# A change to a kernel

A Trainium2 kernel in raw Bass for eight cores. Each change is traced through the code before it is run; then its result is given, and at the end why.

## The inputs

From the reference program:

~~~python
D_MODEL = 2048
BATCH = 16
SEQ = 256
DEPTH = 1
DEC_BATCH = 4
DEC_SEQ = 2048
PAST_LEN = 256
GRID_W = 64
ATT_HEAD_DIM = 64
V_HEAD_DIM = 2 * ATT_HEAD_DIM
ATT_WIDTH = D_MODEL // 2
N_ATT_HEADS = ATT_WIDTH // V_HEAD_DIM
QK_WIDTH = N_ATT_HEADS * 2 * ATT_HEAD_DIM
SGU_WIDTH = D_MODEL // 2
SGU_GROUP_DIM = 128
N_SGU_GROUPS = SGU_WIDTH // SGU_GROUP_DIM
CHUNK = 128
MIX_WIDTH = ATT_WIDTH + SGU_WIDTH
IN_WIDTH = 2 * QK_WIDTH + ATT_WIDTH + 2 * SGU_WIDTH
D_FF = 4 * D_MODEL
Q_BLOCK = 128
ROPE_BASE = 10000.0
EPS = 1e-6
kernel_name = "hybrid_diffattn_sgu_dit_step"
def setup_inputs(seed: int = 0) -> dict:
    key = jax.random.key(seed)
    ks = jax.random.split(key, 24)
    f32 = jnp.float32
    nrm = lambda k, s, sc: jax.random.normal(k, s, f32) * sc
    L, D = DEPTH, D_MODEL
    return {
        "x_prompt": nrm(ks[0], (BATCH, SEQ, D), 1.0),
        "x_sample": nrm(ks[1], (DEC_BATCH, DEC_SEQ, D), 1.0),
        "cache_k": nrm(ks[2], (DEC_BATCH, L, PAST_LEN, N_ATT_HEADS, 2, ATT_HEAD_DIM), 1.0),
        "cache_v": nrm(ks[3], (DEC_BATCH, L, PAST_LEN, N_ATT_HEADS, V_HEAD_DIM), 1.0),
        "c": nrm(ks[4], (DEC_BATCH, D), 1.0),
        "c_ctx": nrm(ks[5], (D,), 1.0),
        "w_ada": nrm(ks[6], (L, D, 6 * D), 0.5 * D ** -0.5),
        "b_ada": nrm(ks[7], (L, 6 * D), 0.02),
        "norm1_w": 1.0 + nrm(ks[8], (L, D), 0.02),
        "norm2_w": 1.0 + nrm(ks[9], (L, D), 0.02),
        "w_in": nrm(ks[10], (L, D, IN_WIDTH), D ** -0.5),
        "q_norm_w": 1.0 + nrm(ks[11], (L, ATT_HEAD_DIM), 0.02),
        "k_norm_w": 1.0 + nrm(ks[12], (L, ATT_HEAD_DIM), 0.02),
        "lambda_q1": nrm(ks[13], (L, ATT_HEAD_DIM), 0.1),
        "lambda_k1": nrm(ks[14], (L, ATT_HEAD_DIM), 0.1),
        "lambda_q2": nrm(ks[15], (L, ATT_HEAD_DIM), 0.1),
        "lambda_k2": nrm(ks[16], (L, ATT_HEAD_DIM), 0.1),
        "subln_w": 1.0 + nrm(ks[17], (L, V_HEAD_DIM), 0.02),
        "sgu_norm_w": 1.0 + nrm(ks[18], (L, SGU_WIDTH), 0.02),
        "w_s": nrm(ks[19], (L, N_SGU_GROUPS, CHUNK, CHUNK), CHUNK ** -0.5),
        "b_s": 1.0 + nrm(ks[20], (L, N_SGU_GROUPS, CHUNK), 0.01),
        "w_o": nrm(ks[21], (L, MIX_WIDTH, D), MIX_WIDTH ** -0.5),
        "w_ff1": nrm(ks[22], (L, D, D_FF), D ** -0.5),
        "w_ff2": nrm(ks[23], (L, D_FF, D), D_FF ** -0.5),
    }
~~~

## The kernel

This version passes the check below. Parts that the changes do not touch are left out, as marked.

~~~python
import math
import numpy as np
import concourse.bass as bass
import concourse.mybir as mybir
from concourse.bass_utils import run_bass_kernel_spmd
F32 = mybir.dt.float32
BF16 = mybir.dt.bfloat16
AF = mybir.ActivationFunctionType
ALU = mybir.AluOpType
AX = mybir.AxisListType
D = 2048
NCORES = 8
# ... lines 13 to 42 left out
def flat(ap):
    n = len(ap.shape)
    if n == 2:
        return ap
    names = "abcd"[:n - 1]
    return ap.rearrange("p %s -> p (%s)" % (" ".join(names), " ".join(names)))
OWN = (0, 4, 6, 2, 8, 10)
LATE = (12, 14, 16, 18)
G0, G1, G2 = (0, 2), (4, 6), (8, 10)
BLOCK0 = {g: [(k, t) for k in (("v", 0), ("k", 0), ("q", 0)) for t in ts] for g, ts in enumerate((G0, G1, G2))}
BLOCK0[1] += [(("v", 1), t) for t in G0 + G1]
BLOCK0[2] += [(("v", 1), t) for t in G2]
BLOCK = ([(("k", 0), t) for t in (4, 6, 8, 10, 0, 2)] + [(("v", 0), t) for t in (4, 6, 8, 10)] + [(("v", 1), t) for t in (4, 6, 8, 10)]
         + [(("v", 0), t) for t in (0, 2)] + [(("v", 1), t) for t in (0, 2)] + [(("q", 0), t) for t in (4, 6, 0, 2, 8, 10)])
KEPT = [(("v", 0), t) for t in (4, 6, 8, 10)] + [(("v", 1), t) for t in (4, 6, 8, 10)] + [(("v", 0), t) for t in (0, 2)]
KEPT += [(("v", 1), t) for t in (0, 2)] + [(("k", 0), t) for t in (4, 6, 8, 10, 0, 2)] + [(("q", 0), t) for t in (4, 6, 0, 2, 8, 10)]
KINDS = [("k", 1), ("q", 1)] + [(k, p) for p in (2, 3) for k in "kqv"]
FILL = []
for _k in KINDS:
    FILL += [(_k, t) for t in OWN + (() if _k[0] == "q" else LATE)]
GATES = [(0, 4), (0, 6), (0, 8), (0, 10), (1, 4), (1, 6), (1, 8), (1, 10), (0, 0), (0, 2), (1, 0), (1, 2)]
GATES += [(nb, t) for nb in (2, 3) for t in (4, 6, 8, 10, 0, 2)]
FILL += [(("g", nb), t) for nb, t in GATES]
WKINDS = KINDS + [("g", nb) for nb in range(4)]
LASTU = {k: max(i for i, u in enumerate(FILL) if u[0] == k) for k in WKINDS}
FIRSTU = {k: min(i for i, u in enumerate(FILL) if u[0] == k) for k in WKINDS}
NSLOT, NPAIR, PRE = 152, 38, 3
def ended(m0, m1):
    return [n for n in range(len(FILL)) if m0 < 32 * n + 32 <= m1]
ITEMS = []
for _h in range(2):
    for _q, _ks in [(0, (0, 1)), (256, (2, 3))] + [(512 + 256 * i, range(4, 22)) for i in range(4)]:
        _ks = list(_ks)
        ITEMS += [(_h, _q, kt, kt == _ks[0], kt == _ks[-1]) for kt in _ks]
def burst(s):
    p, i = divmod(s, NPAIR)
    return p, ITEMS[4 * i:4 * i + 4]
def parts(s):
    its = burst(s)[1]
    cut = [j for j in range(1, 4) if its[j][3]]
    j = cut[0] if cut else 4
    return range(0, j), range(j, 4)
def qblocks(s, js):
    p, its = burst(s)
    return [(2 * p + its[j][0], its[j][1]) for j in js if its[j][4]]
def meets(s):
    return 0 < s <= NSLOT and bool(parts(s - 1)[1])
FILL_ENDS = [32 * PRE]
for _s in range(NSLOT):
    FILL_ENDS.append(FILL_ENDS[-1] + (32 if meets(_s) and _s not in (1, 20) or _s == 95 else 16))
FILL_ENDS.append(32 * len(FILL))
def fill_end(s):
    return FILL_ENDS[s]
def ended_in(s):
    return ended(fill_end(s), fill_end(s + 1)) if 0 <= s <= NSLOT else []
ADA_TILE, ADA_COLS = 6, 24
TILE_SLOT, COLS_SLOT, ADA_UNIT = {}, {}, {}
for _s in range(4, NSLOT - 1):
    _u, _r = divmod(fill_end(_s), 32)
    _a = len(ADA_UNIT)
    _free = not qblocks(_s - 2, range(4)) and not qblocks(_s - 1, range(4))
    if _r == 0 and fill_end(_s + 2) == 32 * _u + 32 and _a < 24 and _free:
        TILE_SLOT[_s], COLS_SLOT[_s + 1], ADA_UNIT[_a] = _a, (_a, _u), _u
assert len(ADA_UNIT) == 24
UNIT_ADA = {u: a for a, u in ADA_UNIT.items()}
KQ = [(("k", 0), t) for t in (4, 6, 8, 10, 0, 2)]
# ... lines 109 to 117 stand in the diff
NKR = 8
QB = [(2 * p + h, q) for p in range(4) for h in range(2) for q in (0, 256, 512, 768, 1024, 1280)]
QPOS = {b: n for n, b in enumerate(QB)}
UORD = (6, 7, 0, 1, 2, 3, 4, 5)
UUNITS = [(gi, tb) for gi in UORD for tb in range(3)]
MIX_AFTER = {n: range(0) if n < 9 else range(min(2 * (n - 9), n - 1), min(2 * (n - 8), n)) if n < 23 else range(22, 24) for n in range(24)}
assert [m for n in range(24) for m in MIX_AFTER[n]] == list(range(24))
FOLD = 3
def ff1_order(rd):
    if rd:
        return [(j, f, tb) for j in range(4) for f in range(2) for tb in range(3)]
    seq = [(j, f, tb) for j in (0, 1) for f in range(2) for tb in (0, 1)] + [(j, f, 2) for j in (0, 1) for f in range(2)]
    return seq + [(j, f, tb) for j in (2, 3) for f in range(2) for tb in range(3)]
WF = [x for rd in range(8) for x in [("1", rd, j) for j in range(4)] + [("2", rd, j) for j in range(4)]]
def build_program(table):
    nc = bass.Bass("TRN2", target_bir_lowering=False)
    sig = lambda name: Signal(nc, name, table)
    sigs = lambda name, n: [Signal(nc, "%s%d" % (name, i), table) for i in range(n)]
    def din(name, shape):
        return nc.dram_tensor(name, list(shape), F32, kind="ExternalInput").ap()
    def dout(name, shape):
        return nc.dram_tensor(name, list(shape), F32, kind="ExternalOutput").ap()
    xp = din("xp", [512, D]); xs = din("xs", [2048, D])
    ck = din("ck", [256, 1024]); cv = din("cv", [256, 1024])
    cT = din("cT", [128, 16, 2])
    wa0 = din("wa0", [8, 128, 8192]); wa1 = din("wa1", [32, 128, 4096])
    bcol = din("bcol", [128, 4, 16, 2]); brow = din("brow", [16, 8, 64])
    nwc = din("nwc", [128, 2, 16, 2])
    wqkv = din("wqkv", [12, 128, 4096])
    wg = din("wg", [4, 128, 4096]); wu = din("wu", [8, 128, 2048]); wo = din("wo", [4, 128, 8192])
    wf1 = din("wf1", [32, 128, 4096]); wf2 = din("wf2", [32, 128, 4096])
    qkw = din("qkw", [128, 4, 64]); lamv = din("lamv", [128, 4, 64])
    sublnw = din("sublnw", [128, 128]); sgunw = din("sgunw", [128, 8])
    wsT = din("wsT", [128, 1024]); bsb = din("bsb", [128, 1024])
    ident = din("ident", [128, 128]); selsum = din("selsum", [128, 2]); selrow = din("selrow", [128, 4, 8])
    rcos = din("rcos", [128, 16, 32]); rsin = din("rsin", [128, 16, 32])
    yp = dout("yp", [512, D]); ys = dout("ys", [1024, D]); sk = dout("sk", [512, 1024]); sv = dout("sv", [512, 1024])
    gsc = nc.dram_tensor("gsc", [2, 2, D], F32).ap()
    attd = nc.dram_tensor("attd", [12, 128, 8, 128], BF16).ap()
    x1d = nc.dram_tensor("x1d", [12, 128, D], F32).ap()
    def xrows(tt):
        return xp[tt * 128:(tt + 1) * 128, :] if tt < 4 else xs[(tt - 4) * 128:(tt - 3) * 128, :]
    def yrows(tt):
        return yp[tt * 128:(tt + 1) * 128, :] if tt < 4 else ys[(tt - 4) * 128:(tt - 3) * 128, :]
    def sb(name, shape, dt, off):
        return nc.alloc_sbuf_tensor_at(name, list(shape), dt, offset=SB + off)[:]
    PS = nc.alloc_psum_tensor("ps", [128, 4096], F32)[:]
    PSB = PS.bitcast(BF16)
    def bank(j):
        return PS[:, j * 512:(j + 1) * 512]
    def bank16(j):
        return PSB[:, j * 1024:(j + 1) * 1024]
    at = [0]
    def const(name, shape, dt=F32):
        size = int(np.prod(shape[1:])) * (2 if dt == BF16 else 4)
        a = sb(name, shape, dt, at[0])
        at[0] += (size + 31) // 32 * 32
        return a
    identb = const("identb", [128, 128], BF16)
    scT = const("scT", [128, 16, 32], BF16)
    A1 = const("A1", [128, 16, 2]); S1 = const("S1", [128, 16, 2])
    A2 = const("A2", [128, 16, 2]); S2 = const("S2", [128, 16, 2])
    nw_t = const("nw_t", [128, 2, 16, 2]); bcol_t = const("bcol_t", [128, 4, 16, 2])
    sel_t = const("sel_t", [128, 2]); subw = const("subw", [128, 128]); sgw = const("sgw", [128, 8])
    qkw_t = const("qkw_t", [128, 4, 64])
    neglam = const("neglam", [128, 1]); epsc = const("epsc", [128, 1])
# ... lines 184 to 298 left out
    def tensor_program(pe):
# ... lines 300 to 349 left out
            k, t0 = u
            gate.wait_ge(moded, ("h", b, t0 // 4))
            if k == ("q", 0):
                gate.wait_ge(l_wsl[b % 2], b)
            else:
                gate.wait_ge(l_w0[W0[k], b], 0)
            j = nb[0] % 5
            nb[0] += 1
            open_bank(j, drained, ("b", b, u))
            for i in range(2):
                for kc in range(4 * b, 4 * b + 4):
                    last = mm(bank(j)[:, i * 256:(i + 1) * 256], hts(kc, t0 + i), w0(k, b, kc), kc == 4 * b, kc == 4 * b + 3)
            last.then_inc(full.sem, full.tick(("b", b, u)))
        def late_unit(k, t0):
            j = nb[0] % 5
            nb[0] += 1
            g = (t0 - 12) // 2
            gate.wait_ge(moded, ("late", g, 2))
            gate.wait_ge(copied, ("late", g, 3))
            open_bank(j, copied, ("k", (k, t0)) if k[0] == "k" else ("v", k, t0))
            for i in range(2):
                for kc in range(16):
                    last = mm(bank(j)[:, i * 256:(i + 1) * 256], hts(kc, t0 + i), wr[W0[k]][:, kc, :], kc == 0, kc == 15)
            last.then_inc(full.sem, full.tick((k, t0)))
        turn_own(0)
        ada_part(0, 0)
        turn_own(1)
        for i in (1, 2, 3):
            ada_part(0, i)
        turn_own(2)
        ada_cols(0)
        turn_own(3)
        for i in range(4):
            ada_part(1, i)
        ada_cols(1)
        for u in BLOCK0[0]:
            block_unit(0, u)
        for tt in range(4, 8):
            turn_own(tt)
        for u in BLOCK0[1][:6]:
            block_unit(0, u)
        turn_own(8)
        for u in BLOCK0[1][6:]:
            block_unit(0, u)
        for tt in range(9, 12):
            turn_own(tt)
        ada_part(2, 0)
        ada_part(2, 1)
        for u in BLOCK0[2][:6]:
            block_unit(0, u)
        ada_part(2, 2)
        ada_part(2, 3)
        for u in BLOCK0[2][6:]:
            block_unit(0, u)
        ada_cols(2)
        for i in range(4):
            ada_part(3, i)
        ada_cols(3)
        for b in (1, 2):
            for n, u in enumerate(BLOCK):
                block_unit(b, u)
                if n % 3 == 2:
                    ada_part(2 * b + 2 + n // 12, n // 3 % 4)
                if n == 13:
                    ada_cols(2 * b + 2)
# ... lines 415 to 421 stand in the diff
            if n in LATE_TURN:
                turn_late(LATE_TURN[n])
        def fill(m0, m1):
            for m in range(m0, m1):
                n, r = divmod(m, 32)
                k, t0 = FILL[n]
                i, kc = divmod(r, 16)
                j = 6 + n % 2
                if r == 0:
                    for i4 in range(4):
                        gate.wait_ge(l_wr[WSLOT[k]][i4], k)
                    open_bank(j, drained, (k, t0))
                last = mm(bank(j)[:, i * 256:(i + 1) * 256], hts(kc, t0 + i), wr[WSLOT[k]][:, kc, :], kc == 0, kc == 15)
                if r == 31:
                    last.then_inc(full.sem, full.tick((k, t0)))
                a = UNIT_ADA.get(n)
                if a is not None and r == ADA_TILE:
                    ada_tile(a, 7 - n % 2)
                if a is not None and r == ADA_COLS:
                    ada_tile_cols(a, 7 - n % 2, modl)
        def ada_tile(a, j):
            for i4 in range(4):
                gate.wait_ge(l_wr[2][i4], ("a", a))
            open_bank(j, gstep, ("cols", a))
            for kc in range(16):
                last = mm(bank(j)[32 * (kc % 4):32 * (kc % 4) + 32, 0:256], scT[:, kc, :], wr[2][:, kc, :], kc < 4, kc >= 12)
            last.then_inc(full.sem, full.tick(("a1", a)))
        def ada_tile_cols(a, j, mod):
            gate.wait_ge(copied, ("mod1", a))
            if a >= 16:
                gate.wait_ge(l_sel8, 0)
                for i in range(4):
                    last = mm(bank(j)[0:8, 0:64], sel8[:, i, :], mod[:, i * 64:(i + 1) * 64], i == 0, i == 3)
                last.then_inc(full.sem, full.tick(("c1", a)))
                return
            for i in range(2):
                last = mm(bank(j)[:, i * 2:i * 2 + 2], mod[:, i * 128:(i + 1) * 128], sel_t, i == 0, i == 1)
            last.then_inc(full.sem, full.tick(("c1", a)))
        def scores(s):
            p, its = burst(s)
            for h, q0, kt, _, _ in its:
                if kt < 20:
                    u = (("k", p), kt // 2 * 2)
                    gate.wait_ge(turned[CPOS[u] % NKR], u)
                else:
                    gate.wait_ge(turned[CPOS["c", p] % NKR], ("c", p))
                u = (("q", p), q0 // 128)
                gate.wait_ge(turned[CPOS[u] % NKR], u)
            if s:
                gate.wait_ge(exped, (s - 1, 1))
            else:
                for j in range(4):
                    gate.wait_ge(*user[j])
            for j, (h, q0, kt, _, _) in enumerate(its):
                for m in range(2):
                    r = slice(m * 64, m * 64 + 64)
                    last = mm(PS[:, m * 1024 + j * 256:m * 1024 + (j + 1) * 256], KT[p % 2][r, kt, h, :],
                              QT[p % 2][r, q0 // 128:q0 // 128 + 2, h, :], True, True)
            last.then_inc(scored.sem, scored.tick(s))
        def values(s, js):
            p, its = burst(s)
            for j in js:
                h, q0, kt, first, end = its[j]
                gate.wait_ge(exped, (s, 1))
                if kt < 20:
# ... lines 487 to 617 left out
    for t0 in LATE:
        VREADY[0, t0] = (copied, ("v", ("v", 0), t0))
        VREADY[1, t0] = (copied, ("v", ("v", 1), t0))
    for p in (2, 3):
        for t0 in OWN + LATE:
# ... lines 623 to 626 left out
    def scalar_program(act):
# ... lines 628 to 636 left out
        def x_square(tt):
            own = tt < 12
            x, y = (xt[tt % 3], xn[tt % 4]) if own else (xtl[tt % 2], xnl[tt % 4])
            gate.wait_ge(l_first[tt] if tt < 2 else l_x[tt % 3] if own else l_xl[tt % 2], tt)
            if tt == 0:
                gate.wait_ge(consts, "eps")
            if own and tt >= 4:
                gate.wait_ge(full, ("t", tt - 4, 1))
            if tt >= 16:
                gate.wait_ge(full, ("tl", (tt - 16) // 2, 3))
            if tt == 12:
                gate.wait_ge(full, ("a", 7, 3))
            act.activation(out=y, in_=x, func=AF.Square, accum_out=stx[:, tt, 0:1]).then_inc(squared.sem, squared.tick(("sq", tt)))
            gate.wait_ge(squared, ("sq", tt))
            root(stx[:, tt, 0:1], stx[:, tt, 1:2], 1.0 / D, tt, squared)
# ... lines 652 to 656 left out
                                   func=AF.Copy).then_inc(copied.sem, copied.tick(("t", tt, q)))
        def mod_copy(u):
            gate.wait_ge(full, ("a", u, 3))
            if u:
                gate.wait_ge(full, ("c", u - 1))
            act.activation(out=mod0, in_=bank(7), func=AF.Copy).then_inc(copied.sem, copied.tick(("mod", u)))
        def late_copy(g):
            for k2 in (1, 3):
                gate.wait_ge(full, ("tl", g, k2))
                gate.wait_ge(moded, ("cols", 7))
                for u in KEPT[4 * g:4 * g + 4]:
                    if u[0][0] == "k":
                        gate.wait_ge(headed, u)
                        gate.wait_ge(spun, u)
                    elif u[1] < 4:
                        gate.wait_ge(s_v0[SV0[u]], 0)
                        gate.wait_ge(valued, ("v", u[0][1], u[1]))
                    else:
                        gate.wait_ge(drained, ("b", 3, u))
                for c in range(4):
                    kc = 4 * k2 + c
                    i = act.activation(out=hts(kc, 12 + 2 * g, 2), in_=bank16(6)[:, c * 256:(c + 1) * 256], func=AF.Identity,
                                       bias=S1[:, kc, 1:2], scale=A1[:, kc, 1:2])
                i.then_inc(copied.sem, copied.tick(("late", g, k2)))
        def late_v(k, t0):
            gate.wait_ge(full, (k, t0))
            act.activation(out=VV[k[1]][:, t0:t0 + 2, :, 0:128], in_=v4(bank_of_late[k, t0]), func=AF.Copy).then_inc(copied.sem, copied.tick(("v", k, t0)))
        def head_square(u, src, step):
            n = CPOS[u]
            if n:
                prev = [x for x in CHAIN[:n] if x[0] != "c"]
                if prev:
                    gate.wait_ge(headed, ("red", prev[-1]))
            act.activation(out=sq, in_=src, func=AF.Square).then_inc(rooted.sem, rooted.tick(("sq", u)))
        def head_root(u):
            n = CPOS[u] % 16
            gate.wait_ge(headed, ("red", u))
            root(stq[:, n, :], stq[:, n, :], 1.0 / 64, u, rooted)
        for tt in (0, 1):
            x_square(tt)
            own_copy(tt)
        mod_copy(0)
        x_square(2)
        own_copy(2)
        x_square(3)
        own_copy(3)
        mod_copy(1)
        for g in (4, 8):
            x_square(g)
            for tt in range(g, g + 3):
                x_square(tt + 1)
                own_copy(tt)
            own_copy(g + 3)
        for u in range(2, 8):
            mod_copy(u)
            if u == 5:
                gate.wait_ge(consts, "lam_s")
                act.activation(out=lamst[:, 2:4], in_=lamst[:, 0:2], func=AF.Exp).then_inc(squared.sem, squared.tick("lam"))
        def key_copy(u):
            gate.wait_ge(full, u)
            gate.wait_ge(*T1_LAST[u])
            act.activation(out=T1[u], in_=bank_of_late[u], func=AF.Copy).then_inc(copied.sem, copied.tick(("k", u)))
        def kept_square(u):
            if u in acc1:
                gate.wait_ge(drained, ("b", 3, u))
# ... lines 722 to 734 stand in the diff
        late_copy(1)
        kept_square(KQ[3])
        head_root(KQ[2])
        x_square(16)
# ... lines 739 to 783 stand in the diff
                gate.wait_ge(full, (k, t0))
                head_square((k, t0), bank(6 + n % 2), None)
        def unit_root(n):
            if FILL[n][0][0] in "kq":
                head_root(FILL[n])
        for n in ended(0, fill_end(0)):
            unit_square(n)
            unit_root(n)
        for s in range(NSLOT + 2):
            if s < NSLOT:
                gate.wait_ge(scored, s)
                if s == 0:
                    for u in KEPT[16:]:
                        gate.wait_ge(headed, u)
                if s >= 2:
                    pb = parts(s - 2)[1] or parts(s - 2)[0]
                    p, its = burst(s - 2)
                    e = its[pb[-1]]
                    gate.wait_ge(summed, ("q", 2 * p + e[0], e[1]) if e[4] else ("s", s - 2, pb[-1]))
                for m in range(2):
                    act.activation(out=Pt[s % 2][:, m, :], in_=PS[:, m * 1024:m * 1024 + 1024], func=AF.Exp,
                                   scale=0.125).then_inc(exped.sem, exped.tick((s, m)))
            for n in ended_in(s - 2):
                unit_root(n)
            if s >= 2:
                for b in qblocks(s - 2, range(4)):
                    n = QPOS[b]
                    gate.wait_ge(ended_q, ("sq", n))
                    root(stf[:, n % 8, 4:6], stf[:, n % 8, 6:8], 1.0 / 128, ("b", n), rooted)
            for n in ended_in(s):
                unit_square(n)
            a = TILE_SLOT.get(s)
            if a is not None:
                gate.wait_ge(full, ("a1", a))
                if a:
                    gate.wait_ge(full, ("c1", a - 1))
                act.activation(out=modl, in_=bank(7 - ADA_UNIT[a] % 2)[:, 0:256], func=AF.Copy).then_inc(copied.sem, copied.tick(("mod1", a)))
        nc.scalar.preload_act_table_set(GELU_SET)
        def raw_gelu(tt):
            for nb in range(4):
                gate.wait_ge(drained, (("g", nb), tt // 2 * 2))
            act.activation(out=raw[tt], in_=raw[tt], func=AF.Gelu_apprx_tanh,
                           accum_out=stg[:, 0, tt:tt + 1]).then_inc(gelud.sem, gelud.tick(("raw", tt)))
        def u_gelu(n):
            gi, tb = UUNITS[n]
            gate.wait_ge(full, ("u", n))
            if n == 0:
                gate.wait_ge(ended_q, ("o", 47))
            if n == 6:
                for tt in range(4):
                    gate.wait_ge(gated, ("gn1", tt))
            act.activation(out=sguT[:, gi, tb * 512:(tb + 1) * 512], in_=bank(U_BANK[n]), func=AF.Gelu_apprx_tanh).then_inc(gelud.sem, gelud.tick(("u", n)))
        for tt in range(12):
            raw_gelu(tt)
            if tt % 3 == 2:
                u_gelu(tt // 3)
        nc.scalar.preload_act_table_set(LN_SET)
        gate.wait_ge(gated, ("var", 11))
        root(stg[:, 5, :], stg[:, 6, :], 1.0, "g", gelud)
        nc.scalar.preload_act_table_set(GELU_SET)
        for n in range(4, 24):
            u_gelu(n)
        nc.scalar.preload_act_table_set(LN_SET)
        def norm2(tt):
            gate.wait_ge(wed, ("x1", tt, 3))
# ... lines 849 to 870 left out
    for n, u in enumerate(LATE_UNITS):
# ... lines 872 to 895 left out
    def vector_program(dve):
# ... lines 897 to 909 left out
        def x_scale(tt):
            own = tt < 12
            x, y = (xt[tt % 3], xn[tt % 4]) if own else (xtl[tt % 2], xnl[tt % 4])
            gate.wait_ge(squared, tt)
            ts_(y, x, stx[:, tt, 1:2], None, ALU.mult).then_inc(normed.sem, normed.tick(("x", tt)))
# ... lines 915 to 967 left out
        def late_mod(g):
            for k2 in (0, 2):
                gate.wait_ge(full, ("tl", g, k2))
                for u in KEPT[4 * g:4 * g + 4]:
                    if u[0][0] == "k":
                        gate.wait_ge(headed, u)
                        gate.wait_ge(spun, u)
                    elif u[1] < 4:
                        gate.wait_ge(s_v0[SV0[u]], 0)
                        gate.wait_ge(valued, ("v", u[0][1], u[1]))
                    else:
                        gate.wait_ge(drained, ("b", 3, u))
                for c in range(4):
                    kc = 4 * k2 + c
                    i = ts_(hts(kc, 12 + 2 * g, 2), bank16(5)[:, c * 256:(c + 1) * 256], A1[:, kc, 1:2], S1[:, kc, 1:2], ALU.mult, ALU.add)
                i.then_inc(moded.sem, moded.tick(("late", g, k2)))
# ... lines 984 to 1050 left out
        def kept_end(u):
            k, t0 = u
            if t0 < 4:
                prompt_end(u, acc1[u], t0, k)
            else:
                zn = free_kr(u)
                gate.wait_ge(rooted, u)
                gate.wait_ge(spun, u)
                tt_(g8(zn), g8(Z[u]), rb(u), ALU.mult).then_inc(headed.sem, headed.tick(u))
# ... lines 1060 to 1065 left out
            else:
                z = free_kr(u)
            dve.tensor_copy(out=z, in_=bank(j)).then_inc(drained.sem, drained.tick(u))
        def unit_sums(u):
            head_red(u)
            if u[1] >= 4:
                gate.wait_ge(drained, u)
                gate.wait_ge(*T2_LAST[u])
                sines(u, kr[CPOS[u] % NKR], t2).then_inc(headed.sem, headed.tick(("sin", u)))
        def unit_add(u):
            if u[1] >= 4:
                gate.wait_ge(spun, u)
                gate.wait_ge(headed, ("sin", u))
                tt_(T1[u], T1[u], t2, ALU.add).then_inc(headed.sem, headed.tick(("sum", u)))
        def unit_last(u):
            k, t0 = u
            if t0 < 4:
                gate.wait_ge(drained, u)
                prompt_end(u, T1[u], t0, k)
                return
            gate.wait_ge(rooted, u)
            gate.wait_ge(headed, ("sum", u))
            tt_(g8(kr[CPOS[u] % NKR]), g8(T1[u]), rb(u), ALU.mult).then_inc(headed.sem, headed.tick(u))
        x_scale(0)
        x_scale(1)
        x_scale(2)
        x_scale(3)
        mod_cols(0)
        mod_cols(1)
        modulate(0, 0)
        for n, u in enumerate(BLOCK0[0]):
            block_drain(0, u)
            if n in (2, 4):
                x_scale(3 + n // 2)
        for tt in range(4, 8):
            if tt >= 6:
                x_scale(tt)
            own_out(tt)
        modulate(0, 1)
        for n, u in enumerate(BLOCK0[1]):
            if n % 2 == 0 and n < 8:
                x_scale(8 + n // 2)
            block_drain(0, u)
        modulate(0, 2)
        for u in BLOCK0[2]:
            block_drain(0, u)
        mod_cols(2)
        mod_cols(3)
        for g in (1, 2, 0):
            modulate(1, g)
        for b in (1, 2):
            for n, u in enumerate(BLOCK):
                block_drain(b, u)
                if n == 13:
                    mod_cols(2 * b + 2)
            if b == 1:
                tables()
            mod_cols(2 * b + 3)
            if b == 1:
                lam_end()
            for g in (1, 2, 0):
                modulate(b + 1, g)
        def kept(us):
            for u in us:
                kept_red(u)
            for u in us:
# ... lines 1132 to 1162 stand in the diff
        kept_red(KL[0])
        late_mod(3)
        kept_end(KL[0])
        dve.memset(VV[1][:, 0:4, :, 128:130], 1.0)
        dve.memset(VV[1][:, 12:22, :, 128:130], 1.0).then_inc(valued.sem, valued.tick(("ones", 1)))
        order = CHAIN[7:16]
        kept_red(order[0])
        for u, w in zip(order, order[1:]):
            kept_red(w)
            kept_end(u)
        kept_end(order[-1])
        def unit_drain(n):
            u = FILL[n]
            k, t0 = u
            j = 6 + n % 2
            gate.wait_ge(full, u)
            if k[0] in "kq":
                unit_out(u, j)
            elif k[0] == "v":
                if t0 < 4:
                    if S_T3[u]:
                        gate.wait_ge(s_t3, S_T3[u])
                    dve.tensor_copy(out=t3, in_=bank(j)).then_inc(drained.sem, drained.tick(u))
                    gate.wait_ge(drained, u)
                    dve.tensor_copy(out=VV[k[1] % 2][:, t0:t0 + 2, :, 0:128], in_=v4(t3)).then_inc(valued.sem, valued.tick(("v", k[1], t0)))
                else:
                    dve.tensor_copy(out=VV[k[1] % 2][:, t0:t0 + 2, :, 0:128], in_=v4(bank(j))).then_inc(drained.sem, drained.tick(u))
            else:
                r = rawa[:, t0:t0 + 2, :] if t0 < 4 else rawb[:, t0 - 4:t0 - 2, :]
                nb = k[1]
                dve.tensor_copy(out=r[:, :, nb * 256:(nb + 1) * 256], in_=bank(j).rearrange("p (t n) -> p t n", t=2)).then_inc(
                    drained.sem, drained.tick(u))
        def block_out(b):
            n = QPOS[b]
            gate.wait_ge(summed, ("q",) + b)
            if n >= 3:
                gate.wait_ge(ended_q, n - 3)
            dve.tensor_copy(out=ot[n % 3][:, :, :, 0:129], in_=bview(bank(4), ((512, 2), (130, 2), (1, 129)))).then_inc(
                ended_q.sem, ended_q.tick(("o", n)))
        def block_end(b):
            n = QPOS[b]
            st, o = stf[:, n % 8, :], ot[n % 3]
            if n == 0:
                gate.wait_ge(consts, "lam")
            gate.wait_ge(ended_q, ("o", n))
            dve.reciprocal(out=st[:, 0:4].rearrange("p (m t) -> p m t", m=2),
                           in_=o[:, :, :, 128]).then_inc(ended_q.sem, ended_q.tick(("r", n)))
            gate.wait_ge(ended_q, ("r", n))
            tt_(o[:, 0, :, 0:128], o[:, 0, :, 0:128], bview(st[:, 0:1], ((1, 2), (0, 128))), ALU.mult).then_inc(
                ended_q.sem, ended_q.tick(("o0", n)))
            ts_(st[:, 2:4], st[:, 2:4], neglam[:, 0:1], None, ALU.mult).then_inc(ended_q.sem, ended_q.tick(("l", n)))
            gate.wait_ge(ended_q, ("l", n))
            for i in range(2):
                x = stt_(o[:, 0, i, 0:128], o[:, 1, i, 0:128], st[:, 2 + i:3 + i], o[:, 0, i, 0:128], ALU.mult, ALU.add)
            x.then_inc(ended_q.sem, ended_q.tick(("d", n)))
            w = on[n % 4]
            if n >= 4:
                gate.wait_ge(s_on[n % 4], n - 4)
            gate.wait_ge(ended_q, ("d", n))
            for i in range(2):
                x = stt_(w[:, i * 128:(i + 1) * 128], o[:, 0, i, 0:128], 1.0, o[:, 0, i, 0:128], ALU.mult, ALU.mult, accum_out=st[:, 4 + i:5 + i])
            x.then_inc(ended_q.sem, ended_q.tick(("sq", n)))
        def block_scale(b):
            n = QPOS[b]
            st, o, w = stf[:, n % 8, :], ot[n % 3], on[n % 4]
            gate.wait_ge(rooted, ("b", n))
            gate.wait_ge(ended_q, ("sq", n))
            for i in range(2):
                c = slice(i * 128, (i + 1) * 128)
                x = stt_(w[:, c], o[:, 0, i, 0:128], st[:, 6 + i:7 + i], subw, ALU.mult, ALU.mult)
            x.then_inc(ended_q.sem, ended_q.tick(n))
# ... lines 1234 to 1394 left out
    for n, u in enumerate(LATE_UNITS):
# ... lines 1396 to 1399 left out
    for u in CHAIN:
# ... lines 1401 to 1411 left out
        if u in KL:
# ... lines 1413 to 1423 left out
    def gpsimd_program(pool):
# ... lines 1425 to 1485 left out
            z = Z[u]
            gate.wait_ge(headed, ("sin", u))
            pool.tensor_tensor(out=bview(z, d1), in0=bview(z, d1), in1=bview(ct, ((64, 2), (0, 4), (1, 64))), op=ALU.mult).then_inc(
                spun.sem, spun.tick(("c", u)))
            pool.tensor_tensor(out=z, in0=z, in1=TB[u], op=ALU.add)._wait_ge(spun.sem, spun.at(("c", u))).then_inc(spun.sem, spun.tick(u))
        def unit_spin(u):
            k, t0 = u
            ct = (cosq if k[0] == "q" else cosk)[:, t0 - 4, :]
            gate.wait_ge(drained, u)
            gate.wait_ge(*T1_LAST[u])
            pool.tensor_tensor(out=bview(T1[u], d1), in0=bview(kr[CPOS[u] % NKR], d1), in1=bview(ct, ((64, 2), (0, 4), (1, 64))),
                               op=ALU.mult).then_inc(spun.sem, spun.tick(u))
        for u in KQ[:4] + KL[:2] + QQ[:1]:
            kept_spin(u)
        gate.wait_ge(full, (("v", 0), 18))
        kind_load(("k", 1))
        for u in (QQ[1], KL[2]):
            kept_spin(u)
        gate.wait_ge(full, KL[3])
        kind_load(("q", 1))
        for u in (KL[3], QQ[4], QQ[5]):
            kept_spin(u)
        gate.wait_ge(drained, ("b", 3, (("q", 0), 10)))
        gate.wait_ge(full, ("b", 3, (("q", 0), 10)))
        cached(0)
        gate.wait_ge(full, (("v", 1), 18))
        tile_load(0)
        for n in ended(0, fill_end(0)):
            if FILL[n][0][0] in "kq" and FILL[n][1] >= 4:
                unit_spin(FILL[n])
        nk = 2
        done = {n: s for s in range(NSLOT) for n in ended_in(s)}
        for s in range(NSLOT):
            for n in ended_in(s):
                if FILL[n][0][0] in "kq" and FILL[n][1] >= 4:
                    unit_spin(FILL[n])
            if TILE_SLOT.get(s, 23) < 23:
                gate.wait_ge(full, ("a1", TILE_SLOT[s]))
                tile_load(TILE_SLOT[s] + 1)
            if nk < len(WKINDS) and done[LASTU[WKINDS[nk - 2]]] <= s:
                gate.wait_ge(full, FILL[LASTU[WKINDS[nk - 2]]])
                kind_load(WKINDS[nk])
                nk += 1
            for p in (1, 2, 3):
                if s == (NPAIR * (p - 1) + 4 if p > 1 else 14):
                    if p > 1:
                        gate.wait_ge(summed, ("q", 2 * p - 3, 1280))
                    cached(p)
        def wu_load(n):
            gi, b = UORD[n], n % 3
            if n >= 3:
                gate.wait_ge(full, ("u", 3 * (n - 3) + 2))
            else:
                gate.wait_ge(headed, (("q", 3), 10))
                for j in range(NKR):
                    gate.wait_ge(turned[j], LAST_KR[j])
            for i in range(2):
                load(flat(wu_t[b])[:, i * 1024:(i + 1) * 1024], wu[gi][:, i * 1024:(i + 1) * 1024], l_wu[b][i], gi)
        def wo_load(i):
            for j in range(4):
                load(flat(wo_t[i])[:, j * 2048:(j + 1) * 2048], wo[i][:, j * 2048:(j + 1) * 2048], l_wo[i][j], 0)
        for n in range(3):
            wu_load(n)
        gate.wait_ge(summed, ("q", 7, 1280))
        load(wsb, wsT, l_ws, 0)
        gate.wait_ge(full, FILL[-1])
# ... lines 1552 to 1564 stand in the diff
        wo_load(3)
        wu_load(7)
        def g2w_load(a):
            for i in range(4):
                load(flat(g2w)[:, i * 1024:(i + 1) * 1024], wa1[a][:, i * 1024:(i + 1) * 1024], l_g2w[i], a)
        def wf_load(n):
            k = WF[n]
            w = WFBUF[k]
            if n == 0 or n == 1:
                gate.wait_ge(gated, ("out", 23))
                gate.wait_ge(full, ("mix", 23))
            elif n == 2:
                gate.wait_ge(full, ("o", 11, 3))
            elif n == 3:
                gate.wait_ge(normed, ("x2", 11))
                gate.wait_ge(s_x1[0], 9)
                gate.wait_ge(s_x1[2], 11)
                gate.wait_ge(s_x1[1], 10)
            else:
                x = WF[n - 4] if n < 6 else WF[n - 2]
                gate.wait_ge(full, ("f1", x[1], 2 * x[2] + 1, 2) if x[0] == "1" else ("f2", x[1], x[2], 11))
            load(wf_t[w], (wf1 if k[0] == "1" else wf2)[k[1] * 4 + k[2]], l_wf[w], k)
        for n in range(4):
            wf_load(n)
        gate.wait_ge(wed, ("x1", 11, 3))
        g2w_load(24)
        g2_before = {10: 25, 11: 26, 12: 27, 13: 28, 18: 29, 19: 30, 20: 31}
        for n in range(4, len(WF)):
            if n in g2_before:
                gate.wait_ge(full, ("a1", g2_before[n] - 1))
                g2w_load(g2_before[n])
            if n == 22:
                gate.wait_ge(s_gc, 31)
                gate.wait_ge(full, ("a1", 31))
                load(g2_t, bass.AP(gsc.tensor, 2 * D, [[0, 128], [D, 2], [1, D]]), l_g2, 0)
            wf_load(n)
    LAST_KR = {CPOS[u] % NKR: u for u in CHAIN}
    def sync_program(sp):
        gate = Gate(sp)
        def copy(out, src, s, step):
            sp.dma_start(out=out, in_=src).then_inc(s.sem, s.tick(step, 16))
        copy(cT_t, cT, l_cT, 0)
        copy(xt[0], xrows(0), l_first[0], 0)
        copy(xt[1], xrows(1), l_first[1], 1)
        copy(bcol_t, bcol, l_bc, 0)
        copy(nw_t, nwc, l_nw, 0)
        copy(sel_t, selsum, l_sel, 0)
        copy(sel8, selrow, l_sel8, 0)
        gate.wait_ge(l_x[2], 11)
        copy(qkw_t, qkw, l_qkw, 0)
        copy(lam_t, lamv, l_lam, 0)
        copy(subw, sublnw, l_sub, 0)
        copy(sgw, sgunw, l_sgw, 0)
        copy(tab, rcos, l_tab, 0)
        gate.wait_ge(normed, ("x", 9))
        copy(tab2, rsin, l_tab2, 0)
        def rows(dst, t0, p):
            return dst[t0 * 128:(t0 + 2) * 128, p * 256:(p + 1) * 256].rearrange("(t p) n -> p t n", p=128)
        def turn(u):
            j = CPOS[u] % NKR
            if u[0] == "c":
                p = u[1]
                dst = KT[p % 2][:, 20:22]
                gate.wait_ge(l_ck, p)
            else:
                (kind, p), t0 = u
# ... lines 1631 to 1650 left out
        for u in KQ[4:]:
# ... lines 1652 to 1871 left out
~~~

## The check

Each version is built for the chip and then run in the instruction-level simulator with its race detector on. The run must end, and the outputs must be finite and agree with the reference within bounds. A version can fail by a data race, a semaphore race, a deadlock, NaN or inf, wrong values, a read of memory that it has not written, or a refusal by the build. The simulator fills memory that was never written with NaN and refuses most reads of bytes that still belong to an earlier tile.

## Change 1, to the kernel above

~~~diff
--- before.py
+++ after.py
@@ -109,9 +109,8 @@
 QQ = [(("q", 0), t) for t in (4, 6, 0, 2, 8, 10)]
 KL = [(("k", 0), t) for t in LATE]
 CHAIN = KQ + KL[:2] + QQ[:3] + KL[2:3] + QQ[3:4] + KL[3:] + QQ[4:] + [("c", 0)]
-LATE_UNITS = [(("v", 0), 12), (("v", 1), 12), KL[0], (("v", 0), 14), (("v", 1), 14), KL[1], (("v", 0), 16), (("v", 1), 16),
-              (("v", 0), 18), KL[2], (("v", 1), 18), KL[3]]
-LATE_TURN = {0: 1, 4: 2, 6: 3}
+LATE_UNITS = [(("v", 0), 12), KL[0], (("v", 0), 14), KL[1], (("v", 0), 16), KL[2], (("v", 0), 18), KL[3]] + [(("v", 1), t) for t in LATE]
+LATE_TURN = {0: 1, 2: 2, 4: 3}
 for _p in range(1, 4):
     CHAIN += [u for u in FILL if u[0] == ("k", _p)] + [("c", _p)] + [u for u in FILL if u[0] == ("q", _p)]
 CPOS = {u: n for n, u in enumerate(CHAIN)}
@@ -415,7 +414,7 @@
             ada_cols(2 * b + 3)
         for n, u in enumerate(BLOCK):
             block_unit(3, u)
-            if n == 14:
+            if n == 11:
                 turn_late(0)
         for n, u in enumerate(LATE_UNITS):
             late_unit(*u)
@@ -722,13 +721,13 @@
             else:
                 gate.wait_ge(copied, ("k", u))
             head_square(u, Z[u], None)
+        x_square(12)
         kept_square(KQ[0])
-        x_square(12)
         x_square(13)
         kept_square(KQ[1])
         head_root(KQ[0])
+        x_square(14)
         late_copy(0)
-        x_square(14)
         head_root(KQ[1])
         x_square(15)
         kept_square(KQ[2])
@@ -739,45 +738,45 @@
         late_v(("v", 0), 12)
         x_square(17)
         head_root(KQ[3])
-        late_v(("v", 1), 12)
-        kept_square(KQ[4])
         key_copy(KL[0])
         late_v(("v", 0), 14)
         late_copy(2)
+        kept_square(KQ[4])
+        x_square(18)
         kept_square(KQ[5])
         head_root(KQ[4])
-        x_square(18)
-        late_v(("v", 1), 14)
         x_square(19)
+        key_copy(KL[1])
+        kept_square(KL[0])
         head_root(KQ[5])
-        kept_square(KL[0])
         late_v(("v", 0), 16)
+        late_copy(3)
+        kept_square(KL[1])
         head_root(KL[0])
-        key_copy(KL[1])
-        kept_square(KL[1])
-        late_copy(3)
+        key_copy(KL[2])
         kept_square(QQ[0])
         head_root(KL[1])
-        late_v(("v", 1), 16)
+        late_v(("v", 0), 18)
         kept_square(QQ[1])
         head_root(QQ[0])
-        late_v(("v", 0), 18)
         kept_square(QQ[2])
         head_root(QQ[1])
-        key_copy(KL[2])
         kept_square(KL[2])
         head_root(QQ[2])
-        late_v(("v", 1), 18)
+        key_copy(KL[3])
         kept_square(QQ[3])
         head_root(KL[2])
-        key_copy(KL[3])
+        late_v(("v", 1), 12)
         kept_square(KL[3])
         head_root(QQ[3])
+        late_v(("v", 1), 14)
         kept_square(QQ[4])
         head_root(KL[3])
         kept_square(QQ[5])
         head_root(QQ[4])
+        late_v(("v", 1), 16)
         head_root(QQ[5])
+        late_v(("v", 1), 18)
         def unit_square(n):
             k, t0 = FILL[n]
             if k[0] in "kq":
@@ -1132,31 +1131,32 @@
                 kept_end(u)
         for n, u in enumerate(BLOCK):
             block_drain(3, u)
-            if n in (6, 13):
+            if n in (3, 5):
+                x_scale(12 + n // 5)
+            if n in (7, 12):
                 kept_red(KQ[n // 12])
-            if n in (9, 12):
-                x_scale(n // 3 + 9 if n == 9 else 13)
-            if n == 14:
+            if n == 13:
                 late_mod(0)
-        kept_end(KQ[0])
-        x_scale(14)
+            if n in (16, 18):
+                x_scale(n // 2 + 6 if n == 16 else 15)
+            if n == 20:
+                kept_end(KQ[0])
         kept_end(KQ[1])
-        x_scale(15)
         kept_red(KQ[2])
         late_mod(1)
         kept_red(KQ[3])
+        x_scale(16)
         for u in BLOCK[14:18]:
             kept_value(u)
+        x_scale(17)
         kept_end(KQ[2])
-        x_scale(16)
-        x_scale(17)
         kept_end(KQ[3])
+        late_mod(2)
         kept_red(KQ[4])
-        late_mod(2)
+        x_scale(18)
+        x_scale(19)
         kept_red(KQ[5])
         kept_end(KQ[4])
-        x_scale(18)
-        x_scale(19)
         kept_end(KQ[5])
         dve.memset(VV[0][:, 12:22, :, 128:130], 1.0)
         dve.memset(VV[0][:, 0:4, :, 128:130], 1.0).then_inc(valued.sem, valued.tick(("ones", 0)))
@@ -1552,13 +1552,12 @@
         wo_load(0)
         gate.wait_ge(s_gc, 23)
         load(g1_t, bass.AP(gsc.tensor, 0, [[0, 128], [D, 2], [1, D]]), l_g1, 0)
-        wu_load(3)
+        for n in (3, 4, 5):
+            wu_load(n)
         gate.wait_ge(full, ("a1", 23))
         for tt in range(4):
             gate.wait_ge(gated, ("gn1", tt))
         wo_load(1)
-        wu_load(4)
-        wu_load(5)
         gate.wait_ge(gated, ("gn", 2))
         wo_load(2)
         wu_load(6)
~~~

### Trace

1. The hunks in order, without judgement.
- `LATE_UNITS` and `LATE_TURN`: the late projection units are reordered, so v0 and k alternate and the four v1 units come last. `turn_late(1)`, `(2)`, `(3)` now follow units 0, 2 and 4. This touches banks 0 to 4 through `nb[0] % 5`.
- Tensor program: `turn_late(0)` follows block unit n == 11 of b = 3 instead of n == 14. It touches banks 5 and 6 and the `full` steps `("tl", 0, k2)`.
- Scalar program: `x_square`, `late_copy`, `key_copy`, `late_v`, `kept_square` and `head_root` are reordered. It touches `squared`, `copied`, `rooted`, `xnl` and `sq`.
- Vector program: in the b = 3 drain loop, `x_scale(12)` and `(13)` move to n = 3 and 5, `kept_red` to 7 and 12, `late_mod(0)` to 13, `x_scale(14)` and `(15)` to 16 and 18, and `kept_end(KQ[0])` to 20. The tail is reordered.
- Pool program: `wu_load(4)` and `(5)` move ahead of the wait for `("a1", 23)` and of `wo_load(1)`.

2. Late units, checked by number. The new list is n0 v0/12, n1 KL[0] (12), n2 v0/14, n3 KL[1], n4 v0/16, n5 KL[2], n6 v0/18, n7 KL[3], n8 to n11 v1/12 to 18. Unit n2 needs group 1, which is turned after n0. Unit n4 needs group 2, turned after n2. Unit n6 needs group 3, turned after n4. Every group is turned before its first use. Banks repeat every five units: n5 reuses the bank of n0, n6 that of n1, and n11 that of n6. The scalar copies run v0/12, KL[0], v0/14, KL[1], v0/16, KL[2], v0/18, KL[3], then the v1 units, which is the tensor order, so the reuse waits form no cycle among these copies.

3. `turn_late(0)` on the tensor queue. The b = 3 loop is `block_unit(3, u)`, then `if n == 11: turn_late(0)`. The tensor queue therefore holds units 0 to 11, all of `turn_late(0)`, then units 12 to 23. The Trainium skill's TensorE page says that MATMULs start and complete in program order and only weight loads are pulled ahead, so unit 12 cannot run while an instruction of `turn_late(0)` waits.

The inputs are the normalised tiles 12 and 13. Does the vector engine make them in time? `if n in (3, 5): x_scale(12 + n // 5)` gives 12 at n = 3 and 13 at n = 5. These follow drains 0 to 3 and 0 to 5, which need only tensor units up to 5. On the scalar queue `x_square(12)` is first, and `x_square(13)` comes after `kept_square(KQ[0])`, which waits at most for drain 0, of `BLOCK[0]`. Both inputs arrive, and `turn_late(0)` can start.

4. The banks of `turn_late(0)`. Its body is among the lines left out, but its readers are printed. `late_mod(g)` takes `for k2 in (0, 2)`, waits `full` at `("tl", g, k2)`, and reads `bank16(5)[:, c * 256:(c + 1) * 256]` for c = 0 to 3. That is 1024 bf16 columns, the whole 2 KiB bank 5, for k2 = 0 and the same bytes again for k2 = 2. `late_copy(g)` does the same with bank 6 for k2 = 1 and 3. So the transposes of one group pass through bank 5 twice. The second pass may be written only after the vector engine has read the first, which it signals with `moded` at `("late", 0, 0)`.

5. Can the vector engine give that signal? Its queue is strict FIFO. The loop is `block_drain(3, u)`, then at n == 12 `kept_red(KQ[1])`, then at n == 13 `late_mod(0)`. Before the first instruction of `late_mod(0)` come the drains of `BLOCK[12]` (v1/8) and `BLOCK[13]` (v1/10). Each drain reads the bank that its block unit filled, announced by `last.then_inc(full.sem, full.tick(("b", b, u)))`. Tensor units 12 and 13 stand behind `turn_late(0)`.

The cycle is:
- The tensor engine, in `turn_late(0)`, cannot refill bank 5 until the vector engine finishes k2 = 0 of `late_mod(0)`.
- The vector engine cannot reach `late_mod(0)` until it drains units 12 and 13.
- Units 12 and 13 cannot start until the tensor engine leaves `turn_late(0)`.

6. Could something break the cycle? The scalar engine frees only bank 6: its `late_copy(0)` handles k2 = 1 and 3. No other printed reader of bank 5 for group 0 exists. The printed call is a plain `turn_late(0)`, with no splitting by k2. Does the kernel before the change have the same shape? There the tensor call follows n == 14 and `late_mod(0)` follows drain 14, so the vector engine waits only for units already issued before the turn. After the change the turn follows 11 and the mod follows 13, a gap of two units. If the hidden body had no wait before k2 = 2, the result would be an overwrite of bank 5 while or before it is read. The release wait is what the two passes over one bank require, so the stop is the reading supported here.

7. The scalar queue up to that point. `kept_square(KQ[1])` waits `headed` at `("red", KQ[0])`, given by the vector engine at n = 7, which is reached. `x_square(14)` then needs tile 14 loaded into `xtl[0]`; the lines that load it are left out. `late_copy(0)` needs `drained` for v0 at t = 4 to 10, which are drains 6 to 9, all reached. It can finish k2 = 1 but not k2 = 3 if the transposes go in the order 0, 1, 2, 3. The scalar engine then waits as well and cannot help.

8. The vector tail. `kept_end(KQ[0])` at n = 20 needs the pool's spin and the scalar's root of KQ[0], both independent of later drains. `x_scale(16)` and `(17)` now precede `kept_end(KQ[2])`. Whether the hidden tile loads wait on something after that cannot be told, as those lines are left out. `kept_value` for `BLOCK[14:18]` still precedes `late_mod(2)`, which waits for the `valued` steps of the prompt v units. That order holds.

9. The pool hunk. `wu_load(3)` waits `full` at `("u", 2)`, `wu_load(4)` at `("u", 5)` and `wu_load(5)` at `("u", 8)`. They now run before `wo_load(1)`, and u_gelu for unit 6 and later waits `gated` at `("gn1", tt)` for four tiles. Unit 8 being full may depend on bank release by u_gelu of earlier units, and those wait on vector work, not visibly on `wo_load(1)`. The deciding lines are left out, and this point is far later than the stop in step 5.

10. Weighing. The deadlock of step 5 follows from queue order and is met on every schedule in the b = 3 block of projections, before any attention burst. A race on bank 5 is the only other reading and needs a missing wait in the hidden body. The pool reorder and the hidden loads are at most possible and come later or are unseen. The forecast is a deadlock among the tensor and vector engines, with the scalar engine stuck behind them.

Verdict before the run: it deadlocks (chance of passing: 3 in 100).

### Result

The version deadlocked.

~~~text
DeadlockException: Deadlock detected!
simulate(): machine quiescent with 5 timeline(s) still parked — deadlock:
  Core 0: DVE waits for PE, PE waits for DVE.
  Core 0: DVE is stuck at I-20562 (EventSemaphore, just before kernel.py:898): bank_full (Sem100) is 150 and must be >= 153. PE I-1422 (Matmult, kernel.py:327) would add 1, but comes 8 instructions after I-1414, where PE is stuck; 865 more instructions would add to it.
  Core 0: PE is stuck at I-1414 (EventSemaphore, just before kernel.py:327): modulated (Sem105) is 28 and must be >= 29. DVE I-20581 (TensorScalarPtr, kernel.py:902) would add 1, but comes 19 instructions after I-20562, where DVE is stuck; 10 more instructions would add to it.
  Core 0: SP is stuck at I-25313 (EventSemaphore, just before kernel.py:1604): bank_drained (Sem103) is 84 and must be >= 87. DVE I-20564 (TensorTensor, kernel.py:898) would add 1, but comes 2 instructions after I-20562, where DVE is stuck; 103 more instructions would add to it.
  Core 0: PL is stuck at I-24722 (EventSemaphore, just before kernel.py:1488): heads_normed (Sem110) is 2 and must be >= 4. DVE I-20567 (TensorReduce, kernel.py:1013) would add 1, but comes 5 instructions after I-20562, where DVE is stuck; 233 more instructions would add to it.
  Core 0: ACT is stuck at I-18263 (EventSemaphore, just before kernel.py:677): bank_full (Sem100) is 150 and must be >= 152. PE I-1422 (Matmult, kernel.py:327) would add 1, but comes 8 instructions after I-1414, where PE is stuck; 865 more instructions would add to it.
~~~

## Trying a fix

Step 5 found this cycle. PE I-1414 needs `bank_full`'s partner, modulated, at 29: the k2 = 0 pass of `late_mod(0)`. DVE I-20562 needs bank_full 153, block unit 12, behind the turn. A repair must put `late_mod(0)` before drain 12; this keeps the early turn.

~~~diff
--- before.py
+++ after.py
@@ -1136,5 +1136,5 @@
             if n in (7, 12):
                 kept_red(KQ[n // 12])
-            if n == 13:
+            if n == 11:
                 late_mod(0)
             if n in (16, 18):
~~~

After drain 11 the vector engine enters `late_mod(0)`, whose waits cover only drains 6 to 9 and the turn itself; tiles 12 and 13 are already scaled, so both bank 5 passes can finish before unit 12. The risk is a second fault behind this one: `key_copy(KL[2])` and `key_copy(KL[3])` now precede `head_root(KL[1])` and `head_root(KL[2])`, and their `T1_LAST` waits are left out. That keeps the forecast only moderately favourable. Chance of passing: 64 in 100.

The patched version deadlocked.

~~~text
DeadlockException: Deadlock detected!
simulate(): machine quiescent with 5 timeline(s) still parked — deadlock:
  Core 0: ACT waits for PL, PL waits for DVE, DVE waits for ACT.
  Core 0: ACT is stuck at I-18374 (EventSemaphore, just before kernel.py:717): rotated (Sem111) is 12 and must be >= 14. PL I-24738 (TensorTensor, kernel.py:1488) would add 1, but comes 1 instruction after I-24737, where PL is stuck; 47 more instructions would add to it.
  Core 0: PL is stuck at I-24737 (EventSemaphore, just before kernel.py:1488): heads_normed (Sem110) is 25 and must be >= 27. DVE I-20719 (TensorReduce, kernel.py:1013) would add 1, but comes 1 instruction after I-20718, where DVE is stuck; 210 more instructions would add to it.
[cut]
~~~

### A second try, on top of the first

The first fault is gone and one it hid shows; the printed part is cut after ACT and PL. ACT waits for rotated 14 at `T1_LAST` in `key_copy`. Rotary units on the pool queue add two each; KQ[:4] and KL[:2] give 12, so 14 is QQ[0]. PL I-24737 needs heads_normed 27, its sine step, behind DVE's reduction at I-20718. That reduction likely waits for `kept_square(QQ[0])`, which the change put behind `key_copy(KL[2])` on the scalar queue. The copy must follow that square; after `head_root(KL[1])` it still precedes `late_v(("v", 0), 18)`, in tensor order. `key_copy(KL[3])` was likewise pulled ahead of `kept_square(QQ[3])` and `head_root(KL[2])`. Its wait is left out, so it goes back behind both as a likely second case.

~~~diff
--- before.py
+++ after.py
@@ -754,7 +754,7 @@
         kept_square(KL[1])
         head_root(KL[0])
-        key_copy(KL[2])
         kept_square(QQ[0])
         head_root(KL[1])
+        key_copy(KL[2])
         late_v(("v", 0), 18)
         kept_square(QQ[1])
@@ -764,7 +764,7 @@
         kept_square(KL[2])
         head_root(QQ[2])
-        key_copy(KL[3])
         kept_square(QQ[3])
         head_root(KL[2])
+        key_copy(KL[3])
         late_v(("v", 1), 12)
         kept_square(KL[3])
~~~

`kept_red(QQ[0])` precedes `kept_end(KL[1])` on the vector queue, so its square lets the sine step and then the spin of QQ[0] finish before `key_copy(KL[2])` needs them. Delaying the two copies holds only the banks that v1/16 and no later late unit need, and the late copies keep the tensor order. The remaining risk is a hidden wait or a race in the reordered v1 units, or in the later weight loads, which no run has reached. Chance of passing: 76 in 100.

The patched version passed the check.

The patched version passed; it was not run on a chip. The runs confirm the `late_mod(0)` move and that the two copy moves together suffice. The `key_copy(KL[3])` move was never tested alone and guesses at a left-out wait. "add two each" holds for `kept_spin`; `unit_spin` adds one. The second message has DVE stuck at I-20718; the reduction itself is I-20719. Putting `late_mod(0)` before drain 12 was not the only repair of the first cycle: the turn could instead go back behind unit 13. The patch cures both cycles. `key_copy(KL[2])` still stands earlier than before the change; `key_copy(KL[3])` is back directly behind `head_root(KL[2])`, perhaps needlessly. The rest of the change stays.

## Why change 1 failed

Each engine takes its queue in order, so work moved ahead in one queue must not need a step whose producer waits for work left behind it. Before the change, `turn_late(0)` and `late_mod(0)` both came after block unit 14, and nothing that the vector engine needed to reach `late_mod(0)` stood behind the turn. The change put the turn behind unit 11 but `late_mod(0)` behind drain 13, so drains 12 and 13 needed units behind the turn.

The second fault breaks the same rule. `key_copy(KL[2])` writes `T1[KL[2]]` after its `T1_LAST` wait, which the message shows as a wait for the pool's spin of QQ[0]. That spin needs a sine step that the vector engine makes in queue order after QQ[0]'s reduction, and this likely needs the square. The square stood behind the copy. Before the change the copy came after `kept_square(QQ[0])` and even after `head_root(QQ[1])`, which protected it.

The in-order queues, which the Trainium skill's PSUM page states for VectorE, ScalarE and GpSimdE and which hold for MATMULs, would hang a chip too; not run.

The trace in hindsight. The forecast was right. Step 5 decided it. Step 4's inferred second-pass wait rested on the left-out body of `turn_late`; the first stall, on `modulated`, confirms it and settles step 6's doubt. Step 7's guess about where the scalar engine stops agrees with the first message. Step 2 compared the scalar copies only with the tensor order. It did not weigh `key_copy(KL[2])` against the pool's and vector engine's work on QQ[0], where the second fault lay. Steps 8 and 9 left points open over left-out lines; the patched version, which keeps the vector tail and the pool hunk, passed, so neither stops the run.

To carry over. When a block that refills one PSUM bank is moved earlier in the producer's queue, check that its reader's place moves too: the reader must not stand behind a drain of work that the producer issues after the block. When a copy into a reused buffer is moved earlier, check likewise that the buffer's last user does not need work that now stands behind the copy.
